# A change to a kernel

A Trainium2 kernel in Tile. Each change is traced through the code before it is run; then its result is given, and at the end why.

## The inputs

From the reference program:

~~~python
D_MODEL = 1024
BATCH = 1
SEQ = 2048
DEPTH = 1
DEC_BATCH = 1
DEC_SEQ = 512
PAST_LEN = 128
GRID_W = 64
D_MIX = D_MODEL
N_MIXERS = 4
GROUP_W = D_MIX // N_MIXERS
HEAD_DIM = 64
GROUP_HEADS = GROUP_W // HEAD_DIM
EPS = 1e-6
SGU_CHUNK = 128
DN_HEADS = GROUP_HEADS
DN_DK = HEAD_DIM
DN_DV = HEAD_DIM
DN_CHUNK = 64
CONV_K = 5
DN_CONV_CH = DN_HEADS * (2 * DN_DK + DN_DV)
ATT_HEADS = GROUP_HEADS
ATT_KV_HEADS = 2
ATT_QBLOCK = 128
ROPE_THETA = 10000.0
ROPE_AXIS_DIM = HEAD_DIM // 2
ROPE_FREQS = ROPE_AXIS_DIM // 2
POOL_WINDOWS = (2, 4, 8, 16)
POOL_GROUP = GROUP_W // len(POOL_WINDOWS)
IN_WIDTHS = (
    GROUP_W, GROUP_W, GROUP_W,
    DN_HEADS * DN_DK, DN_HEADS * DN_DK, DN_HEADS * DN_DV,
    DN_HEADS * DN_DV, 2 * DN_HEADS, 2 * DN_HEADS,
    ATT_HEADS * HEAD_DIM, ATT_KV_HEADS * HEAD_DIM,
    ATT_KV_HEADS * HEAD_DIM, ATT_HEADS * HEAD_DIM,
    GROUP_W, GROUP_W,
)
IN_COLS = sum(IN_WIDTHS)
kernel_name = "hybrid_parallel_group_encoder"
~~~

The reference program's inputs, by name, type and shape:

~~~text
x_prompt: float32 [1, 2048, 1024]
x_sample: float32 [1, 512, 1024]
norm_w: float32 [1, 1024]
w_in: float32 [1, 1024, 3088]
sgu_w: float32 [1, 4, 128, 128]
sgu_b: float32 [1, 4, 128]
conv_w: float32 [1, 5, 768]
a_log: float32 [1, 2, 4]
dt_bias: float32 [1, 2, 4]
dn_norm_w: float32 [1, 64]
q_norm_w: float32 [1, 64]
k_norm_w: float32 [1, 64]
pool_w: float32 [1, 4, 64, 64]
pool_scale: float32 [1, 256]
w_out: float32 [1, 1024, 1024]
~~~

## The kernel

This version passes the check below. Parts that the changes do not touch are left out, as marked.

~~~python
from contextlib import ExitStack
import concourse.bass as bass
import concourse.tile as tile
from concourse import mybir
from concourse._compat import with_exitstack
F32 = mybir.dt.float32
F16 = mybir.dt.float16
I32 = mybir.dt.int32
AF = mybir.ActivationFunctionType
ALU = mybir.AluOpType
AX = mybir.AxisListType
PSUM = bass.MemoryType.PSUM
# ... lines 13 to 20 left out
EARLY = 4
# ... lines 22 to 37 left out
class Trunk:
# ... lines 39 to 44 left out
        self.I, self.O = ins, outs
# ... lines 46 to 48 left out
        self.NB, self.NT = self.T // 512, self.T // 128
        self.seqs = [(0, NP), (NP, NS)]
        self.first = {s // 512 for s, n in self.seqs}
        self.last = {(s + n) // 512 - 1 for s, n in self.seqs}
    def rsqrt_pool(self, pool, y, x, shape, tag):
        G, V = self.nc.gpsimd, self.nc.vector
        t = pool.tile(shape, F32, tag=tag + "_t", name=tag + "_t", bufs=2)
        V.tensor_scalar(y.bitcast(I32), x.bitcast(I32), -0.5, MAGIC, op0=ALU.mult, op1=ALU.add)
        for _ in range(3):
# ... lines 58 to 62 left out
        V = self.nc.vector
        t = pool.tile(shape, F32, tag=tag + "_t", name=tag + "_t", bufs=2)
        V.tensor_scalar(y.bitcast(I32), x.bitcast(I32), -0.5, MAGIC, op0=ALU.mult, op1=ALU.add)
        for _ in range(3):
# ... lines 67 to 70 left out
    def pool(self, ctx, name, bufs=1, side="left"):
        p = ctx.enter_context(self.tc.tile_pool(name=name, bufs=bufs, side=side, reuse_waits="tile"))
        self.pools.append((name, p))
        return p
    def split3(self, parts, x, V=None):
        V = V or self.nc.vector
        for i, p in enumerate(parts):
            V.tensor_copy(p, x)
            if i < 2:
                V.tensor_tensor(x, x, p, op=ALU.subtract)
    def bank(self, tag, shape, name):
# ... lines 82 to 94 stand in the diff
        return self.st.tile([128, 8, 128], F32, tag="wst", name="wst")
    def split_w_sb(self, t, w):
        nc = self.nc
        nc.scalar.activation(t[:, 0], w, AF.Copy, scale=WS)
        nc.vector.scalar_tensor_tensor(t[:, 1], w, WS, t[:, 0], op0=ALU.mult, op1=ALU.subtract)
    def mm_fm(self, ps, w, x):
        *_, last = self.mm_parts(ps, w, x)
        return last
# ... lines 103 to 110 stand in the diff
            for p, v in zip(ps, w):
                for i, (a, b) in enumerate(((0, 0), (1, 0), (0, 1))):
                    mm = self.nc.tensor.matmul(p, v[:, a, k, :], x[k][:, b, :], start=k + i == 0, stop=k == 7 and i == 2)
            if mid and k == MID:
                mid(mm.ins)
        return mm.ins
    def consts(self, ctx):
        tc, nc, I = self.tc, self.nc, self.I
        self.cp = cp = self.pool(ctx, "const")
        self.nw = cp.tile([128, 8], F32, name="nw")
        self.ident = cp.tile([128, 128], F32, name="ident")
        self.ps = ctx.enter_context(tc.tile_pool(name="psum", bufs=1, space=PSUM))
# ... lines 123 to 140 stand in the diff
        self.LCJ = cp.tile([128, NT, 8], F32, name="lcj")
        self.C16 = cp.tile([128, NT, 3, 8], F16, name="c16")
        self.EG = [cp.tile([128, NT, 4], F32, name=f"eg{i}") for i in range(2)]
        self.NEG = [cp.tile([128, NT, 4], F32, name=f"neg{i}") for i in range(2)]
        self.KDS = [cp.tile([128, NT, 4], F32, name=f"kds{i}") for i in range(2)]
        self.EGT = cp.tile([128, NT, 8], F32, name="egt")
        self.RQK = cp.tile([128, NT, 8], F32, name="rqk")
    def load(self, name, shape, src=None, pool=None):
        t = (pool or self.cp).tile(shape, F32, tag=name, name=name)
        self.nc.sync.dma_start(t, self.I[name] if src is None else src)
        return t
    def late_consts(self, p):
        nc, I, cp = self.nc, self.I, self.cp
# ... lines 154 to 163 left out
        self.id16 = cp.tile([128, 128], F16, name="id16")
        nc.vector.tensor_copy(self.id16, self.ident)
        self.dnw = cp.tile([128, 1], F32, name="dnw")
        for i in range(2):
            nc.sync.dma_start(self.dnw[i * 64:i * 64 + 64, :], I["dn_norm_w"].rearrange("(p o) -> p o", o=1))
        self.mc = [load("mcf", [128, 128]), load("mcb", [128, 128])]
        self.sel = cp.tile([24, 8], F16, name="sel")
        nc.gpsimd.dma_start(self.sel, I["sel"])
    def phase1(self):
        tc, nc, I = self.tc, self.nc, self.I
        V, A, G, PE = nc.vector, nc.scalar, nc.gpsimd, nc.tensor
        NB = self.NB
        with ExitStack() as ctx:
            P = lambda n, b: self.pool(ctx, n, b, "right")
            xp, ho, sp, rp = P("x1", 5), P("h1o", 1), P("s1", 2), P("raw", 2)
            wp, he, ep, gp = P("w1", 1), P("h1e", 1), P("e1", 2), P("gt", 1)
            W, C = {}, {}
# ... lines 181 to 189 stand in the diff
                nc.sync.dma_start(sgu, I["sguT"])
                C["b"] = sgb = gp.tile([128, 2, 128], F32, name="sgb")
                for h in range(4):
                    nc.sync.dma_start(sgb[(h % 2) * 64:(h % 2) * 64 + 64, h // 2, :],
                                      I["sgu_b"][h:h + 1, :].to_broadcast([64, 128]))
            raws, sums = {}, {}
            def row_sums(b):
                ss = sums[b] = sp.tile([128, 4], F32, tag="ssx", name="ssx")
                for tt in range(4):
                    t0 = b * 512 + tt * 128
                    xm = sp.tile([128, 1024], F32, tag="xm", name="xm")
                    nc.sync.dma_start(xm, I["x"][t0:t0 + 128, :])
                    A.activation(xm, xm, AF.Square, accum_out=ss[:, tt:tt + 1])
            def load_x(b):
                xt = []
                def load_xt(k):
                    if b == 0 and k > 4:
                        xk = ep.tile([128, 512], F32, tag="cv", name="xt") if k < 7 else \
                            ep.tile([128, 512], F32, tag="sq", name="xt", bufs=1)
                    else:
                        xk = xp.tile([128, 512], F32, tag="xt", name="xt")
# ... lines 211 to 241 left out
                r = sp.tile([128, 4], F32, tag="rx", name="rx")
                self.rsqrt(sp, r, ss, [128, 4], "rx")
                rb = self.bank("D", [128, 512], "rb")
# ... lines 245 to 258 stand in the diff
                raw = raws[b]
                sq_ps = self.bank("C", [128, 4, 4], "ssps")
                vs, keys = [], []
                for ct in range(6):
                    cv = ep.tile([128, 512], F32, tag="cv", name="cv")
                    if CVA:
                        A.activation(cv, raw[:, ct, 0:512], AF.Copy, scale=self.convw[:, ct, 0:1])
                    else:
                        V.tensor_scalar(cv, raw[:, ct, 0:512], self.convw[:, ct, 0:1], None, op0=ALU.mult)
                    for i in range(1, 5):
                        V.scalar_tensor_tensor(cv, raw[:, ct, i:i + 512], self.convw[:, ct, i:i + 1], cv,
                                               op0=ALU.mult, op1=ALU.add)
                    if ct < 4:
                        s, pair = 1 - ct // 2, ct % 2
                        dst = cv if s else ep.tile([128, 512], F32, tag=f"k{pair}", name="k", bufs=1)
                        A.activation(dst, cv, AF.Silu)
                        if not s:
                            keys.append(dst)
                        hl = ep.tile([128, 2, 512], F16, tag="hl", name="hl")
                        A.activation(hl[:, 0], dst, AF.Copy, scale=KSC)
                        V.scalar_tensor_tensor(hl[:, 1], dst, KSC, hl[:, 0], op0=ALU.mult, op1=ALU.subtract)
# ... lines 280 to 286 stand in the diff
                        sq = ep.tile([128, 512], F32, tag="sq", name="sq", bufs=1)
                        A.activation(sq, dst, AF.Square)
                        for tt in range(4):
                            PE.matmul(sq_ps[:, tt, pair:pair + 3:2], sq[:, tt * 128:(tt + 1) * 128],
                                      self.ones2, start=True, stop=True)
                    else:
                        v = ep.tile([128, 512], F32, tag=f"v{ct}", name="v", bufs=1)
                        C["silu"] = A.activation(v, cv, AF.Silu).ins
                        vs.append(v)
                x8 = ep.tile([128, 4, 8], F32, tag="x8", name="x8")
                V.tensor_scalar(x8[:, :, 4:8], sq_ps, EPS, None, op0=ALU.add)
                kv = ep.tile([128, 4, 2, 4, 64], F32, tag="kv", name="kv", bufs=1)
# ... lines 299 to 323 left out
                for tt in range(4):
                    if tt % 2 == 0:
                        tp = turn(tt // 2, vs)
# ... lines 327 to 333 stand in the diff
                for ct in range(6):
                    acc = self.bank("P", [128, 512], "acc")
                    self.mm_fm(acc, get_w(ct), xs)
                    A.activation(raw[:, ct, 2:514], acc, AF.Copy, scale=IWS)
# ... lines 338 to 346 left out
            def tmajor(b, xs):
                w = get_w("tm")
                av = ep.tile([128, 4, 256], F32, tag="av", name="av", bufs=1)
# ... lines 350 to 352 left out
                for tt in range(4):
                    t = b * 4 + tt
                    acc = self.bank("P", [128, 512], "acct")
# ... lines 356 to 362 stand in the diff
                    cv3 = acc[:, 256:384].rearrange("p (k d) -> p k d", k=2)
                    A.activation(vt[:, tt, :, 0:64], cv3, AF.Copy, scale=IWS)
                    V.scalar_tensor_tensor(vt[:, tt, :, 65:129], cv3, IWS, vt[:, tt, :, 0:64],
                                           op0=ALU.mult, op1=ALU.subtract)
                    A.activation(self.BA[:, t, :], acc[:, 384:400], AF.Copy, scale=IWS)
                nc.sync.dma_start(self.VT[b], vt.rearrange("p t k d -> p t (k d)"))
                sq = sp.tile([128, 16, 64], F32, tag="xm", name="sqa")
                A.activation(sq.rearrange("p a d -> p (a d)"), av.rearrange("p a d -> p (a d)"), AF.Square)
# ... lines 371 to 389 left out
            self.BA = gp.tile([128, self.NT, 16], F32, name="ba")
# ... lines 391 to 394 left out
            early = ho.tile([128, 2, 8, 512], F16, tag="xs", name="early").bitcast(F32).rearrange(
                "p a k (j c) -> p (a k j c)", c=128).rearrange("p (n k c) -> p n k c", n=4, k=8)
# ... lines 397 to 403 left out
            for b in range(NB):
                xs = nxt
# ... lines 406 to 410 left out
                av = tmajor(b, xs)
# ... lines 412 to 416 left out
    def gates(self, p):
        tc, nc, I = self.tc, self.nc, self.I
        V, A, G, PE = nc.vector, nc.scalar, nc.gpsimd, nc.tensor
# ... lines 420 to 431 left out
        V.tensor_scalar(b, b, 1.0, None, op0=ALU.add)
# ... lines 433 to 435 left out
        V.tensor_tensor(xa, al, bc(dt), op=ALU.add)
        V.scalar_tensor_tensor(e, xa, -1.0, xa, op0=ALU.mult, op1=ALU.min)
        A.activation(e, e, AF.Exp)
        V.tensor_scalar(u, e, 1.0, None, op0=ALU.add)
        A.activation(l, u, AF.Ln)
        V.scalar_tensor_tensor(u, u, -1.0, e, op0=ALU.add, op1=ALU.subtract)
        V.tensor_tensor(l, l, u, op=ALU.subtract)
        V.scalar_tensor_tensor(l, xa, 0.0, l, op0=ALU.max, op1=ALU.add)
# ... lines 444 to 447 left out
        V.tensor_tensor(rk2, rk, rk, op=ALU.mult)
# ... lines 449 to 473 left out
    SRC = ("bz0", "bz1", "QA", "QB", "C", "D", "cz0", "cz1", "dz0", "dz1", "au0", "au1", "az0", "az1")
    def fold(self):
        nc, I, G, PE, A = self.nc, self.I, self.nc.gpsimd, self.nc.tensor, self.nc.scalar
# ... lines 477 to 484 left out
    def weights(self, *names):
        nc, I, PE, A = self.nc, self.I, self.nc.tensor, self.nc.scalar
        off, src = 0, {}
        for n in self.SRC:
            wd = 64 if n in "CD" else 128
# ... lines 490 to 493 left out
        for n in names:
            self.W2[n] = self.wp.tile([128, 2, 8, 128], F16, tag=f"w2_{self.nw2 % 5}", name="w2")
            self.nw2 += 1
            w = self.stage()
            if n in fold:
                ct, cs, cd = fold[n]
                dxt = self.stage().rearrange("p a b -> p (a b)")
                nc.sync.dma_start(dxt, I["wdxT"][ct * 128:ct * 128 + 128, :])
                m = cs.stop - cs.start
                for kh in range(2):
                    fp = self.bank("F", [128, 4, 128], "foldp")
                    for k in range(4):
                        PE.matmul(fp[:, k, 0:m], dxt[:, (kh * 4 + k) * 128:(kh * 4 + k) * 128 + 128], self.bd[:, ct, cs],
                                  start=True, stop=True)
# ... lines 508 to 514 stand in the diff
        V, A, G, PE = nc.vector, nc.scalar, nc.gpsimd, nc.tensor
        NB, W = self.NB, self.W2
        if "qw" not in vars(self):
            wp = self.wp
            self.qw = qw = wp.tile([128, 4], F32, name="qw")
            nc.sync.dma_start(qw, I["qkw"])
            V.tensor_scalar(qw[:, 0:2], qw[:, 0:2], 0.125 * IWS, None, op0=ALU.mult)
            V.tensor_scalar(qw[0:64, 3:4], qw[0:64, 3:4], -1.0, None, op0=ALU.mult)
            self.pedge = wp.tile([128, 2, 2, 8], F32, name="pedge")
            nc.sync.dma_start(self.pedge, I["pedge"])
            self.pinv = wp.tile([128, 2], F32, name="pinv")
            nc.sync.dma_start(self.pinv, I["pinv"])
            self.rexp, self.blk = [], wp.tile([128, 8], F32, name="blk")
            nc.sync.dma_start(self.blk, I["blk"])
            for h in (4, 2):
                self.rexp.append(wp.tile([3 * h, 128], F16, name=f"rexp{h}"))
# ... lines 531 to 543 left out
        def gate(n, xs, dst, tags, acc=None):
            if acc is None:
                acc = self.bank(tags, [128, 512], "accz")
# ... lines 547 to 599 left out
        def pool_ready(b, f):
# ... lines 601 to 606 left out
                G.tensor_copy(before[:, 520:528], raw[:, 8:16])
                pool_block(b - 1, f)
            if b in self.last:
# ... lines 610 to 623 stand in the diff
            V.tensor_tensor(t[1], c, cs[:, 1], op=ALU.mult)
            V.tensor_tensor(a, a, cs[:, 0], op=ALU.mult)
            V.tensor_tensor(c, c, cs[:, 0], op=ALU.mult)
            V.tensor_tensor(a, a, t[1], op=ALU.subtract)
            V.tensor_tensor(c, c, t[0], op=ALU.add)
        def finish_q(b, q, rt):
# ... lines 630 to 634 left out
            for i in range(2):
                A.activation(s[:, 0, i], q[i], AF.Copy)
                V.tensor_tensor(s[:, 1, i], q[i], s[:, 0, i], op=ALU.subtract)
            store_qk(self.QS[b], s)
        def rope_k(kt, ks, cs):
            V.scalar_tensor_tensor(kt, kt, qw[:, 2:3], cs[:, 0], op0=ALU.mult, op1=ALU.mult)
            V.scalar_tensor_tensor(ks, ks, qw[:, 3:4], cs[:, 1], op0=ALU.mult, op1=ALU.mult)
            G.tensor_tensor(kt, kt, ks, op=ALU.add)
        def finish_k(b, kt, rt):
            s = ep.tile([128, 2, 2, 512], F16, tag="qk16", name="k16", bufs=1)[:, :, 0:1]
            with urgent():
                rb = norm_spread(rt, 2)
# ... lines 647 to 653 stand in the diff
                    late.pop(0)()
        urgent = lambda: tc.high_priority(offset=URG)
# ... lines 656 to 665 stand in the diff
            xs = xs or load_xs(b)
            for n in names:
                if n[0] in "bc":
                    z = tmp512("zz", ZT)
                    yield from gate(n, xs, z, tags)
                    nc.sync.dma_start(self.SZ[b]["bc".index(n[0]) * 2 + int(n[2])], z)
# ... lines 672 to 679 left out
                if n[0] == "a":
                    acc = self.bank(tags, [128, 512], "accu")
# ... lines 682 to 692 left out
        def chain(sq, h, finish):
            st = {}
# ... lines 695 to 701 left out
        for b in range(NB if stop is None else stop):
# ... lines 703 to 706 left out
            xs = load_xs(b)
            tags = tags_of(b)
            lo, hi = slice(0, 64), slice(64, 128)
            def col(n):
                acc = self.bank(tags, [128, 512], "accq")
# ... lines 712 to 716 left out
            if "QA" in names:
                q = [ep.tile([128, 512], F32, tag=f"q{i}", name="q", bufs=1) for i in range(2)]
                sqs = []
                for i, n in enumerate(("QA", "QB")):
                    acc, mm = col(n)
# ... lines 722 to 728 left out
            if "E" in names:
                acc, mm = col("E")
# ... lines 731 to 734 left out
            if "C" in names:
                kt, ks = [ep.tile([128, 512], F32, tag=f"k{i}", name="k", bufs=1) for i in range(2)]
                raw = new_raw(b, 0)
                ac, ad = (self.bank(tags, [128, 512], "accq") for _ in range(2))
                mm = self.mm_fm2((ac, ad), (W["C"], W["D"]), xs, later)
# ... lines 740 to 756 left out
    def phase3(self, kp, ap, wp, ep, e5, rest, post):
        tc, nc, I = self.tc, self.nc, self.I
        V, A, G, PE, NB = nc.vector, nc.scalar, nc.gpsimd, nc.tensor, self.NB
        if True:
# ... lines 761 to 777 left out
            def row_max(seq, b, h):
                s0, n, KA, KB, vt = seq
# ... lines 780 to 782 left out
                mm = ap.tile([128, 4, nsc], F32, tag="mm", name="mm")
# ... lines 784 to 798 left out
            def attn(seq, b, h, nxt):
                s0, n, KA, KB, vt = seq
                nst, kv = n // 128, h // 2
# ... lines 802 to 805 left out
                O = self.bank("O", [128, 4, 65], "O")
                for st in range(nst):
# ... lines 808 to 818 left out
                    for qt in range(4):
                        q = slice(qt * 128, qt * 128 + 128)
                        for i, (w, a, z) in enumerate(((0, 0, 65), (0, 65, 129), (1, 0, 65))):
                            mm = PE.matmul(O[:, qt, 0:z - a], p[:, w, q], v[:, a:z], start=st == 0 and qt == 0 and i == 0,
# ... lines 823 to 840 left out
            def outproj(b):
# ... lines 842 to 847 left out
                def units():
                    for tt in range(4):
# ... lines 850 to 865 left out
                        dst = self.O[0][t0:t0 + 128, :] if t0 < self.NP else self.O[1][t0 - self.NP:t0 - self.NP + 128, :]
# ... lines 867 to 883 left out
            def load_kv(s0, n):
                KA, KB = [], []
                vt = kp.tile([128, n // 512, 4, 2, 130], F16, tag=f"vt{s0}", name="vt3")
                for b in range(n // 512):
                    nc.sync.dma_start(vt[:, b].rearrange("p t k d -> p t (k d)"), self.VT[s0 // 512 + b])
                for kv in range(2):
# ... lines 890 to 901 stand in the diff
            work = []
            for s0, n in self.seqs:
                if True:
                    seq = load_kv(s0, n)
                work += [(seq, b, h) for b in range(s0 // 512, (s0 + n) // 512) for h in range(4)]
            with tc.high_priority(offset=2000000):
                for _ in row_max(*work[0]):
# ... lines 909 to 919 left out
    def run(self):
        tc = self.tc
        self.ropeng = tc.nc.gpsimd
        with ExitStack() as ctx:
            self.consts(ctx)
            self.st = self.pool(ctx, "wst", 2, "right")
            with ExitStack() as c1:
# ... lines 927 to 929 left out
                with ExitStack() as c2:
# ... lines 931 to 942 left out
                    wp = self.pool(c1, "wo")
# ... lines 944 to 954 left out
                self.phase3(kp, ap, wp, e3, lambda: self.pool(c1, "e5"), rest(), lambda b: post(po, b))
    def front(self, dp, dq):
        nc = self.nc
        V, A, G, PE = nc.vector, nc.scalar, nc.gpsimd, nc.tensor
        TTs = [dp.tile([128, 8, 128], F32, name=f"tt{d}") for d in range(2)]
        Tns = [dp.tile([128, 8, 64], F32, name=f"tn{d}") for d in range(2)]
        for x in TTs + Tns:
            G.memset(x, 0.0)
        done, st = [], {}
        def pre(t):
# ... lines 965 to 980 stand in the diff
                PE.matmul(gp, self.id16, self.neg[d].unsqueeze(1).to_broadcast([128, 4, 128]), start=True, stop=False,
                          skip_group_check=True)
                dt = dq.tile([128, 4, 128], F32, tag="dt", name="dt", bufs=3)
                for u in range(4):
                    PE.matmul(gp[:, u, :], self.sel[:, d * 4 + u:d * 4 + u + 1].to_broadcast([24, 128]), ct,
# ... lines 986 to 988 left out
                dts.append(dt)
            for d in range(2):
                nls.append(dp.tile([128, 4, 128], F32, tag="nl", name="nl", bufs=8 + 2 * EARLY))
            for par in range(2):
                kk = self.bank(grp, [128, 2, 2, 128], "kk")
                for pr in range(2):
                    for x in (kx, ky):
                        PE.matmul(kk[:, pr].rearrange("p s f -> p (s f)"), kx[:, par * 2 + pr, 0, :],
                                  x[:, par * 2 + pr].rearrange("p s f -> p (s f)"), start=x is kx, stop=x is ky)
                us = slice(par * 2, par * 2 + 2)
                for d in range(2):
                    V.scalar_tensor_tensor(nls[d][:, us, :], kk[:, :, 0, :], -1.0 / KSC ** 2, dts[d][:, us, :],
# ... lines 1001 to 1021 stand in the diff
            b = tds[0][0] // 4
            done.append(b)
            nf = dp.tile([128, 1056], F32, tag="lnl", name="lnl", bufs=1)
            xf = dp.tile([128, 1056], F32, tag="lx", name="lx", bufs=1)
# ... lines 1026 to 1028 left out
            nl, xt, nh, xh = sq(nf), sq(xf), halves(nf), halves(xf)
            nc.sync.dma_start(nf[:, 0:1024], self.DG[b])
            G.memset(xf, 0.0)
            G.memset(xf[:, 0:1024:33], 1.0)
            def dot(out, x, y, shape):
# ... lines 1034 to 1040 left out
            z = xt[:, 0:16, 16:32]
            for k in range(0, 16, 4):
                dot(z[:, k:k + 4, :], nl[:, 16:32, k:16].unsqueeze(1), xt[:, k:k + 4, k:16].unsqueeze(2), [128, 4, 16, 16 - k])
            for k in range(12, -4, -4):
                w = xt[:, 16:20 + k, 16 + k:20 + k].rearrange("p b a -> p a b")
                dot(z[:, :, k:k + 4], w.unsqueeze(1), z[:, :, 0:k + 4].unsqueeze(2), [128, 16, 4, k + 4])
            nc.sync.dma_start(self.XL[b], xf[:, 0:1024])
        def levels(t):
            nls = [[st.pop((t + j, d)) for j in range(2)] for d in range(2)]
# ... lines 1050 to 1062 stand in the diff
                    for B in range(4):
                        r = slice(B * 32, B * 32 + 32)
                        A.activation(TT[r, :, r], d32[r], AF.Copy)
                else:
                    tnd = d32
                    for B in range(4):
                        r = slice(B * 32, B * 32 + 32)
                        V.transpose(TT[r, :, r], d32[r])
                for j in range(2):
                    B = 2 * d + j
                    r = slice(B * 32, B * 32 + 32)
                    A.activation(Tn[r, :, j * 32:j * 32 + 32], tnd[r], AF.Copy)
# ... lines 1075 to 1097 left out
            for d, H, pr, sr in halves:
                if H == d:
                    c0 = pr.start - d * 64
# ... lines 1101 to 1104 left out
            z2p = self.bank("CE", [128, 8, 64], "z2p")
            z2 = dp.tile([128, 8, 64], F32, tag="z", name="z2", bufs=2)
            for u in range(8):
                for d, Pr, Sr in ends:
                    PE.matmul(z2p[Sr, u, :], at(d, u, Pr, Sr), Tns[d][Pr, u, :], start=True, stop=True,
                              tile_position=(Pr.start, Sr.start))
            A.activation(z2, z2p, AF.Copy)
            t2p = self.bank("CE", [128, 8, 64], "t2p")
            for u in range(8):
                for d, Pr, Sr in ends:
                    PE.matmul(t2p[Pr, u, :], z2[Sr, u, :], TTs[d][Sr, u, Sr], start=True, stop=True,
                              tile_position=(Sr.start, Pr.start))
# ... lines 1117 to 1127 stand in the diff
        V, A, G, PE = nc.vector, nc.scalar, nc.gpsimd, nc.tensor
        S = {}
# ... lines 1130 to 1143 stand in the diff
                            kds.unsqueeze(3).to_broadcast([128, 4, 2, 64]), op=ALU.mult)
            G.tensor_tensor(kv[:, 0], kv[:, 0], kds.to_broadcast([128, 4, 64]), op=ALU.mult)
            G.tensor_tensor(k16[:, 1], kv[:, 0].unsqueeze(2).to_broadcast([128, 4, 2, 64]), k16[:, 0], op=ALU.subtract)
            s = S.get((seq, d))
            up = self.bank("D", [128, 512], "up")
            ks = up.rearrange("p (q h d) -> p q h d", q=2, h=4)
            o = dp.tile([128, 4, 64], F32, tag="o", name="o", bufs=3)
            PAIRS = ((0, 0), (0, 1), (1, 0))
            each = lambda x: x.unsqueeze(2).to_broadcast([128, 4, 64])
            if s is None:
                S[seq, d] = dp.tile([128, 4, 64], F32, tag=f"S{seq}{d}", name="S", bufs=1)
# ... lines 1155 to 1170 left out
            av, su = ks[:, 0], ks[:, 1]
# ... lines 1172 to 1230 left out
        for q, (s0, n) in enumerate(self.seqs):
# ... lines 1232 to 1269 left out
def host_arrays(np, inp):
    g = {k: np.asarray(v) for k, v in inp.items()}
    xp, xs = g["x_prompt"][0], g["x_sample"][0]
    NP, NS = xp.shape[0], xs.shape[0]
    x = np.concatenate([xp, xs], 0)
    w = g["w_in"][0]
    names = ["au", "av", "az", "bq", "bk", "bv", "bz", "bb", "ba", "cq", "ck", "cv", "cz", "dx", "dz"]
    widths = [256, 256, 256, 256, 256, 256, 256, 8, 8, 256, 128, 128, 256, 256, 256]
    W, o = {}, 0
    for n, wd in zip(names, widths):
        W[n] = w[:, o:o + wd]
# ... lines 1281 to 1288 stand in the diff
    out["sguT"] = g["sgu_w"][0].transpose(2, 0, 1)
    out["sgu_b"] = g["sgu_b"][0]
    out["ident"] = np.eye(128, dtype=np.float32)
    o2 = np.zeros((128, 2), np.float32)
# ... lines 1293 to 1295 left out
    l, i = np.arange(128)[:, None], np.arange(128)[None, :]
    f4 = np.float32
    out["mgf"], out["mgb"] = (l <= i).astype(f4), (l >= i).astype(f4)
    out["mcf"], out["mcb"] = out["mgf"] - (l <= 63).astype(f4), out["mgb"] - (l >= 64).astype(f4)
    out["lgf"], out["lgb"] = (l > i).astype(f4), (l < i).astype(f4)
    out["negf"], out["negb"] = -60000.0 * (l > i).astype(f4), -60000.0 * (l < i).astype(f4)
    out["dt_bias"], out["a_log"] = g["dt_bias"][0].reshape(8), g["a_log"][0].reshape(8)
# ... lines 1303 to 1309 stand in the diff
    wcol = lambda v, part: v[qx(part) % 64]
    k0, k1 = (wcol(kn, i)[:64] for i in range(2))
    out["qkw"] = np.stack([wcol(qn, 0), wcol(qn, 1), np.concatenate([k0, k1]), np.concatenate([k1, k0])], 1)
    win = np.repeat(np.array([2, 4, 8, 16]), 64).reshape(2, 128)
    out["pinv"] = (1.0 / win).T.astype(f4)
    t = np.arange(8)[None, None, :]
    left = win[:, :, None] / (np.minimum(t, win[:, :, None] // 2) + win[:, :, None] // 2)
    right = win[:, :, None] / (np.minimum(8 - t, win[:, :, None] // 2) + win[:, :, None] // 2)
    out["pedge"] = np.stack([left, right], 2).transpose(1, 0, 2, 3).astype(f4)
    blk = np.zeros((128, 8), f4)
# ... lines 1320 to 1349 left out
~~~

## The check

Each version is built for the chip and then run in the instruction-level simulator with its race detector on. The run must end, and the outputs must be finite and agree with the reference within bounds. A version can fail by a data race, a semaphore race, a deadlock, NaN or inf, wrong values, a read of memory that it has not written, or a refusal by the build. The simulator fills memory that was never written with NaN and refuses most reads of bytes that still belong to an earlier tile. Tile gives a tile its slot at its first write; tiles of one tag take their slots in the order in which the code first writes them, while other ready work may be reordered; a deadlock over slots is found when the kernel is built. The race detector takes semaphore waits and drains, with what follows from them, as order. Queue order serves between TensorE's matmuls and transposes, except in the row-tile case below; on another engine it does not order a compute instruction's write after an earlier compute instruction's read, whatever the distance. It also counts as data races, when nothing orders them, two engines on one PSUM bank and 32-partition quadrant, reads included; two matmuls from different row tiles of one tiling mode into one bank and quadrant; and two Pool instructions in which different Q7 cores both read or both write the same 16 partitions, the cores being counted from each operand's start partition. A wait on an engine's compute instruction covers its earlier compute instructions. Most reads of SBUF or PSUM bytes last written under another tensor's name are refused, padding included.

## Change 1, to the kernel above

~~~diff
--- before.py
+++ after.py
@@ -82,13 +82,15 @@
         g = self.BANKS[tag]
         self.turn[tag] = self.turn.get(tag, -1) + 1
         return self.ps.tile(shape, F32, tag=g[self.turn[tag] % len(g)], name=name, bufs=1)
-    def split_w(self, pool, src, cols, tag, stage=None):
+    def packed(self, w, src, o, n):
+        self.nc.sync.dma_start(w[:, :, :n], src[:, 8 * o:8 * (o + n)].rearrange("p (k c) -> p k c", k=8))
+    def split_w(self, pool, src, o, cols, tag, stage=None):
         nc = self.nc
         t = pool.tile([128, 2, 8, cols], F16, tag=tag, name=tag)
         for c in range(0, cols, 128):
             n = min(128, cols - c)
             w = self.stage() if stage is None else stage
-            nc.sync.dma_start(w[:, :, :n], src[:, c:c + n].rearrange("(k p) c -> p k c", p=128))
+            self.packed(w, src, o + c, n)
             self.split_w_sb(t[:, :, :, c:c + n], w[:, :, :n])
         return t
     def stage(self):
@@ -103,8 +105,8 @@
     def mm_parts(self, ps, w, x):
         for k in range(8):
             for i, (a, b) in enumerate(((0, 0), (1, 0), (0, 1))):
-                xk = x[k][:, b, :] if isinstance(x, list) else x[:, b, k, :]
-                mm = self.nc.tensor.matmul(ps, w[:, a, k, :], xk, start=k + i == 0, stop=k == 7 and i == 2)
+                xk = x[k] if isinstance(x, list) else x[:, k]
+                mm = self.nc.tensor.matmul(ps, w[:, a, k, :], xk[:, b, :], start=k + i == 0, stop=k == 7 and i == 2)
             yield mm.ins
     def mm_fm2(self, ps, w, x, mid=None):
         for k in range(8):
@@ -123,18 +125,16 @@
         self.dram = ctx.enter_context(tc.tile_pool(name="dram", bufs=1, space=DRAM))
         NB, NT = self.NB, self.NT
         d = self.dram
-        self.XS = [d.tile([128, 2, 8, 512], F16, name=f"xs{b}") for b in range(NB)]
-        self.KX = [d.tile([4, 3, 64, 4, 2, 128], F16, name=f"kx{b}") for b in range(NB)]
-        self.KV = [d.tile([4, 128, 512], F32, name=f"kv{b}") for b in range(NB)]
+        self.XS = [d.tile([128, 8, 2, 512], F16, name=f"xs{b}") for b in range(NB)]
+        self.KXV = [d.tile([4, 192, 2048], F16, name=f"kxv{b}") for b in range(NB)]
         self.MIX = [[d.tile([128, 2, 512], F16, name=f"mix{b}_{f}") for f in range(8)] for b in range(NB)]
         self.DG = [d.tile([128, 1024], F32, name=f"dg{b}") for b in range(NB)]
         self.XL = [d.tile([128, 1024], F32, name=f"xl{b}") for b in range(NB)]
         self.OD = [d.tile([128, 4, 256], F32, name=f"od{b}") for b in range(NB)]
-        self.AT = [[d.tile([128, 2, 512], F16, name=f"at{t}_{i}") for i in range(2)] for t in range(NT)]
+        self.ATT = [[d.tile([2, 128, 2, 1024], F16, name=f"att{t}_{i}") for i in range(2)] for t in range(NT // 2)]
         self.SZ = [[d.tile([128, 512], F32, name=f"sz{b}_{f}") for f in range(4)] for b in range(NB)]
         self.QS = [d.tile([2, 4, 64, 512], F16, name=f"qs{b}") for b in range(NB)]
-        self.KS = [d.tile([2, 2, 64, 512], F16, name=f"ks{b}") for b in range(NB)]
-        self.TT = [[d.tile([128, 2, 512], F16, name=f"tt{t}_{i}") for i in range(2)] for t in range(NT)]
+        self.KS = [d.tile([2, 2, 64, n], F16, name=f"ks{s0}") for s0, n in self.seqs]
         self.DIF = [[d.tile([128, 512], F32, name=f"dif{b}_{f}") for f in range(2)] for b in range(NB)]
         self.MXD = [[d.tile([128, 512], F32, name=f"mxd{b}_{f}") for f in range(2)] for b in range(NB)]
         self.VT = [d.tile([128, 4, 260], F16, name=f"vt{b}") for b in range(NB)]
@@ -181,9 +181,9 @@
             def get_w(c, stage=None):
                 if c not in W:
                     if c == "tm":
-                        W[c] = self.split_w(wp, I["wtm"], 400, "wtm")
+                        W[c] = self.split_w(wp, I["wtm"], 0, 400, "wtm")
                     else:
-                        W[c] = self.split_w(wp, I["wg1"][:, c * 128:(c + 1) * 128], 128, f"w1_{c}", stage)
+                        W[c] = self.split_w(wp, I["wg1"], c * 128, 128, f"w1_{c}", stage)
                 return W[c]
             def sgu_consts():
                 C["w"] = sgu = gp.tile([128, 4, 128], F32, name="sgu")
@@ -245,14 +245,14 @@
                 for tt in range(4):
                     PE.matmul(rb[:, tt * 128:(tt + 1) * 128], r[:, tt:tt + 1].to_broadcast([128, 128]),
                               self.ident, start=True, stop=True)
-                xs = (ho if b % 2 else he).tile([128, 2, 8, 512], F16, tag="xs", name="xs")
+                xs = (ho if b % 2 else he).tile([128, 8, 2, 512], F16, tag="xs", name="xs")
                 for k in range(8):
                     stt = V.scalar_tensor_tensor(xt[k], xt[k], self.nw[:, k:k + 1], rb,
                                                  op0=ALU.mult, op1=ALU.mult)
-                    act = A.activation(xs[:, 0, k, :], xt[k], AF.Copy)
+                    act = A.activation(xs[:, k, 0, :], xt[k], AF.Copy)
                     if k == 3:
                         C["stt"], C["act"] = stt.ins, act.ins
-                    (V if b == 0 and k % 2 else G).tensor_tensor(xs[:, 1, k, :], xt[k], xs[:, 0, k, :], op=ALU.subtract)
+                    (V if b == 0 and k % 2 else G).tensor_tensor(xs[:, k, 1, :], xt[k], xs[:, k, 0, :], op=ALU.subtract)
                 nc.sync.dma_start(self.XS[b], xs)
                 return xs
             def conv(b):
@@ -280,7 +280,8 @@
                         for par in range(2):
                             rows = slice(par * 64, par * 64 + 64)
                             for p in range(3):
-                                nc.sync.dma_start(self.KX[b][:, p, :, par * 2 + pair, s, :].rearrange("t d f -> d t f"),
+                                c0 = ((par * 2 + pair) * 2 + s) * 128
+                                nc.sync.dma_start(self.KXV[b][:, p * 64:p * 64 + 64, c0:c0 + 128].rearrange("t d f -> d t f"),
                                                   hl[rows, p % 2].rearrange("d (t f) -> d t f", t=4))
                         if not s:
                             continue
@@ -327,7 +328,8 @@
                     V.tensor_tensor(heads(kv[:, tt, 1]), turned(tp[:, tt % 2]),
                                     vsc[:, tt, :].rearrange("p (a b) -> p a b", a=2).unsqueeze(3).to_broadcast([128, 2, 2, 64]),
                                     op=ALU.mult)
-                nc.sync.dma_start(self.KV[b].rearrange("t p c -> p t c"), kv.rearrange("p t s h d -> p t (s h d)"))
+                nc.sync.dma_start(self.KXV[b][:, 0:128, 1024:2048].rearrange("t p c -> p t c"),
+                                  kv.rearrange("p t s h d -> p (t s h d)").bitcast(F16).rearrange("p (t c) -> p t c", t=4))
             def qkv(b, xs):
                 raw = rp.tile([128, 6, 516], F32, tag="raw", name="raw")
                 raws[b] = raw
@@ -356,7 +358,7 @@
                     n = 0
                     for k in range(8):
                         for a, c in ((0, 0), (0, 1), (1, 0)):
-                            PE.matmul(acc[:, 0:400], xs[:, a, k, tt * 128:(tt + 1) * 128], w[:, c, k, :],
+                            PE.matmul(acc[:, 0:400], xs[:, k, a, tt * 128:(tt + 1) * 128], w[:, c, k, :],
                                       start=n == 0, stop=n == 23)
                             n += 1
                     A.activation(av[:, tt, :], acc[:, 0:256], AF.Copy, scale=IWS)
@@ -508,7 +510,7 @@
                     A.activation(w[:, kh * 4:kh * 4 + 4, cd], fp[:, :, 0:m], AF.Copy)
             if n in src:
                 o, wd = src[n]
-                nc.sync.dma_start(w[:, :, 0:wd], I["wg2"][:, o:o + wd].rearrange("(k p) c -> p k c", p=128))
+                self.packed(w, I["wg2"], o, wd)
             self.split_w_sb(self.W2[n], w)
     def phase2(self, names, ep, shared, stop=None):
         tc, nc, I = self.tc, self.nc, self.I
@@ -610,14 +612,9 @@
                 G.memset(raw[:, 520:528], 0.0)
                 pool_block(b, f)
         def store_qk(dst, s):
-            if s.shape[2] == 2:
-                for half in range(2):
-                    for hl in range(2):
-                        nc.sync.dma_start(dst[hl, :, half * 32:half * 32 + 32, :], s[:, hl, half, :])
-            else:
-                for half in range(2):
-                    for hl in range(2):
-                        nc.sync.dma_start(dst[hl, :, half * 32:half * 32 + 32, :], s[half * 64:half * 64 + 64, hl, 0, :])
+            for half in range(2):
+                for hl in range(2):
+                    nc.sync.dma_start(dst[hl, :, half * 32:half * 32 + 32, :], s[:, hl, half, :])
         def rope_q(a, c, cs):
             t = [tmp512("rt", RT) for _ in range(2)]
             V.tensor_tensor(t[0], a, cs[:, 1], op=ALU.mult)
@@ -647,7 +644,11 @@
                 V.tensor_tensor(kt, kt, rb, op=ALU.mult)
             A.activation(s[:, 0, 0], kt, AF.Copy)
             G.tensor_tensor(s[:, 1, 0], kt, s[:, 0, 0], op=ALU.subtract)
-            store_qk(self.KS[b], s)
+            i = sum(b * 512 >= s0 + n for s0, n in self.seqs)
+            c = b * 512 - self.seqs[i][0]
+            for half in range(2):
+                for hl in range(2):
+                    nc.sync.dma_start(self.KS[i][:, hl, half * 32:half * 32 + 32, c:c + 512], s[half * 64:half * 64 + 64, hl, 0, :])
         def later(ins):
             if late:
                 with tc.issue_after(ins):
@@ -656,10 +657,10 @@
         late = self.late
         def load_xs(b):
             xs = []
-            for k in range(8):
-                x = self.xp.tile([128, 2, 512], F16, tag="xs2", name="xs2", bufs=8)
-                nc.sync.dma_start(x, self.XS[b][:, :, k, :])
-                xs.append(x)
+            for k in range(0, 8, 2):
+                x = self.xp.tile([128, 2, 2, 512], F16, tag="xs2", name="xs2", bufs=4)
+                nc.sync.dma_start(x, self.XS[b][:, k:k + 2])
+                xs += [x[:, 0], x[:, 1]]
             return xs
         def gates(b, xs=None):
             tags = tags_of(b)
@@ -890,12 +891,9 @@
                     ka = kp.tile([128, n], F16, tag=f"ka{s0}{kv}", name="ka")
                     kb = kp.tile([65, n], F16, tag=f"kb{s0}{kv}", name="kb")
                     (V if KBV else G).memset(kb[64:65, :], 1.0)
-                    for b in range(n // 512):
-                        kd = self.KS[s0 // 512 + b]
-                        c = slice(b * 512, b * 512 + 512)
-                        for hl in range(2):
-                            nc.sync.dma_start(ka[hl * 64:hl * 64 + 64, c], kd[hl, kv])
-                        nc.sync.dma_start(kb[0:64, c], kd[0, kv])
+                    kd = self.KS[self.seqs.index((s0, n))][kv]
+                    nc.sync.dma_start(ka, kd.rearrange("i d t -> (i d) t"))
+                    nc.sync.dma_start(kb[0:64], kd[0])
                     KA.append(ka)
                     KB.append(kb)
                 return s0, n, KA, KB, vt
@@ -965,16 +963,11 @@
             grp = "B" if done else "B0"
             kx, ky = [dq.tile([128, 4, 2, 128], F16, tag=f"kx{i}", name="kx", bufs=2) for i in range(2)]
             for i, x in enumerate((kx, ky)):
-                nc.sync.dma_start(x.rearrange("p h s f -> p (h s f)"),
-                                  self.KX[t // 4][t % 4, i:i + 2].rearrange("p d h s f -> (p d) (h s f)"))
-            if t % 4 == 0:
-                ctp = self.bank(grp, [128, 512], "ctp")
-                for i in range(4):
-                    PE.matmul(ctp[0:24, i * 128:i * 128 + 128], self.C16[:, t + i].rearrange("p k c -> p (k c)"), self.id16,
-                              start=True, stop=True)
-                st["ct"] = dq.tile([24, 512], F16, tag="ct", name="ct", bufs=1)
-                A.activation(st["ct"], ctp[0:24, :], AF.Copy)
-            ct = st["ct"][:, t % 4 * 128:t % 4 * 128 + 128]
+                nc.sync.dma_start(x.rearrange("p h s f -> p (h s f)"), self.KXV[t // 4][t % 4, i * 64:i * 64 + 128, 0:1024])
+            ctp = self.bank(grp, [128, 128], "ctp")
+            PE.matmul(ctp[0:24], self.C16[:, t].rearrange("p k c -> p (k c)"), self.id16, start=True, stop=True)
+            ct = dq.tile([24, 128], F16, tag="ct", name="ct", bufs=1)
+            A.activation(ct, ctp[0:24], AF.Copy)
             dts, nls = [], []
             for d in range(2):
                 gp = self.bank(grp, [128, 4, 128], "gp")
@@ -1001,21 +994,27 @@
                                            op0=ALU.mult, op1=ALU.mult)
                     V.scalar_tensor_tensor(dts[d][:, us, :], kk[:, :, 1, :], 1.0 / KSC ** 2, dts[d][:, us, :],
                                            op0=ALU.mult, op1=ALU.mult)
+            if t % 2 == 0:
+                st["dg"] = dq.tile([128, 2, 2, 4, 32], F32, tag="dg", name="dg", bufs=1)
+            dg = st["dg"][:, :, t % 2]
             for d in range(2):
                 nl = nls[d]
-                dg = dq.tile([128, 4, 32], F32, tag="dg", name="dg", bufs=2)
                 for B in range(4):
                     r = slice(B * 32, B * 32 + 32)
                     if d == 0:
-                        V.transpose(dg[r], nl[r, :, r])
+                        V.transpose(dg[r, d], nl[r, :, r])
                     else:
-                        A.activation(dg[r], nl[r, :, r], AF.Copy)
-                l0 = (t % 4 * 2 + d) * 16
-                nc.sync.dma_start(self.DG[t // 4][l0:l0 + 16].rearrange("(u b) (r c) -> (b r) u c", u=4, r=32), dg)
+                        A.activation(dg[r, d], nl[r, :, r], AF.Copy)
+            if t % 2:
+                l0 = t // 2 % 2 * 64
+                nc.sync.dma_start(self.DG[t // 4][l0:l0 + 64].rearrange("(v b) (r c) -> (b r) v c", b=4, r=32),
+                                  st["dg"].rearrange("p d j u c -> p (d j u) c"))
+            for d in range(2):
+                nl = nls[d]
                 at = dq.tile([128, 2, 512], F16, tag="at16", name="at16", bufs=2)
                 A.activation(at[:, 0], dts[d].rearrange("p u f -> p (u f)"), AF.Copy)
                 G.tensor_tensor(at[:, 1], dts[d].rearrange("p u f -> p (u f)"), at[:, 0], op=ALU.subtract)
-                nc.sync.dma_start(self.AT[t][d], at)
+                nc.sync.dma_start(self.ATT[t // 2][d][t % 2, :, 0], at.rearrange("p i c -> p (i c)"))
                 st[t, d] = nl
         def lanes(tds):
             L = len(tds) * 16
@@ -1050,13 +1049,13 @@
             at = lambda d, j, rows, cols: nls[d][j // 4][rows, j % 4, cols]
             both = range(2)
             tnds = []
+            d32s = dp.tile([128, 2, 8, 32], F32, tag="d32", name="d32", bufs=1)
+            l0 = t // 2 % 2 * 64
+            nc.sync.dma_start(d32s.rearrange("p d v r -> p (d v) r"),
+                              self.XL[t // 4][l0:l0 + 64].rearrange("(v b) (c r) -> (b c) v r", b=4, c=32))
             for d in both:
                 TT, Tn = TTs[d], Tns[d]
-                d32 = dp.tile([128, 8, 32], F32, tag=f"d32{d}", name="d32", bufs=1)
-                for j in range(2):
-                    l0 = ((t + j) % 4 * 2 + d) * 16
-                    nc.sync.dma_start(d32[:, j * 4:j * 4 + 4], self.XL[t // 4][l0:l0 + 16].rearrange(
-                        "(u b) (c r) -> (b c) u r", u=4, c=32))
+                d32 = d32s[:, d]
                 if d == 0:
                     tnd = dp.tile([128, 8, 32], F32, tag="tnd", name="tnd", bufs=1)
                     V.transpose(tnd.rearrange("p u r -> p (u r)"), d32.rearrange("p u r -> p (u r)"))
@@ -1117,11 +1116,12 @@
             for d, Pr, Sr in ends:
                 TT = TTs[d]
                 A.activation(TT[Pr, :, Sr], t2p[Pr], AF.Copy)
-                t16 = dp.tile([128, 2, 8, 128], F16, tag="tt16", name="tt16", bufs=1)
-                A.activation(t16[:, 0], TT, AF.Copy)
-                (G if d else V).tensor_tensor(t16[:, 1], TT, t16[:, 0], op=ALU.subtract)
-                for j in range(2):
-                    nc.sync.dma_start(self.TT[t + j][d], t16[:, :, j * 4:j * 4 + 4].rearrange("p i u f -> p i (u f)"))
+                t16 = dp.tile([128, 2, 2, 512], F16, tag="tt16", name="tt16", bufs=1)
+                TTj = TT.rearrange("p (j u) f -> p j (u f)", j=2)
+                A.activation(t16[:, :, 0], TTj, AF.Copy)
+                (G if d else V).tensor_tensor(t16[:, :, 1], TTj, t16[:, :, 0], op=ALU.subtract)
+                nc.sync.dma_start(self.ATT[t // 2][d][:, :, 1].rearrange("j p c -> p j c"),
+                                  t16.rearrange("p j i f -> p j (i f)"))
         return pre, lanes, levels
     def recurrence(self, dp):
         nc = self.nc
@@ -1130,14 +1130,13 @@
         done = {}
         def rec(t, d, seq):
             b, tt = t // 4, t % 4
-            kx = dp.tile([128, 4, 2, 128], F16, tag="kx3", name="kx3", bufs=2)
-            nc.sync.dma_start(kx.rearrange("p h s f -> p (h s f)"),
-                              self.KX[b][tt, 0:2].rearrange("p d h s f -> (p d) (h s f)"))
-            kv = dp.tile([128, 2, 4, 64], F32, tag="kv2", name="kv2", bufs=2)
-            nc.sync.dma_start(kv.rearrange("p s h d -> p (s h d)"), self.KV[b][tt])
-            at, TT = [dp.tile([128, 2, 4, 128], F16, tag=n, name=n, bufs=2) for n in ("at2", "tt2")]
-            nc.sync.dma_start(at.rearrange("p i u f -> p i (u f)"), self.AT[t][d])
-            nc.sync.dma_start(TT.rearrange("p i u f -> p i (u f)"), self.TT[t][d])
+            kxv = dp.tile([128, 2048], F16, tag="kxv", name="kxv", bufs=2)
+            nc.sync.dma_start(kxv, self.KXV[b][tt, 0:128])
+            kx = kxv[:, 0:1024].rearrange("p (h s f) -> p h s f", h=4, s=2)
+            kv = kxv.bitcast(F32)[:, 512:1024].rearrange("p (s h d) -> p s h d", s=2, h=4)
+            att = dp.tile([128, 2, 2, 4, 128], F16, tag="att", name="att", bufs=2)
+            nc.sync.dma_start(att.rearrange("p a i u f -> p a (i u f)"), self.ATT[t // 2][d][t % 2])
+            at, TT = att[:, 0], att[:, 1]
             kds = self.KDS[d][:, t, :].unsqueeze(2)
             k16 = dp.tile([128, 2, 4, 2, 64], F16, tag="kd16", name="kd16", bufs=2)
             G.tensor_tensor(k16[:, 0], kv[:, 0].unsqueeze(2).to_broadcast([128, 4, 2, 64]),
@@ -1281,8 +1280,11 @@
         o += wd
     ph = np.concatenate([np.arange(64) + 64 * h for h in (0, 2, 1, 3)])
     out = {"x": x, "xT": x.T, "norm_w": g["norm_w"][0]}
-    out["wg1"] = np.concatenate([W["bq"][:, ph], W["bk"][:, ph], W["bv"][:, ph]], 1)
-    out["wtm"] = np.concatenate([W["av"], W["cv"], W["bb"], W["ba"]], 1)
+    def packed(w, widths):
+        o = np.cumsum([0] + widths)
+        return np.concatenate([w[:, a:b].reshape(8, 128, b - a).transpose(1, 0, 2).reshape(128, -1) for a, b in zip(o, o[1:])], 1)
+    out["wg1"] = packed(np.concatenate([W["bq"][:, ph], W["bk"][:, ph], W["bv"][:, ph]], 1), [128] * 6)
+    out["wtm"] = packed(np.concatenate([W["av"], W["cv"], W["bb"], W["ba"]], 1), [128, 128, 128, 16])
     cw = g["conv_w"][0]
     cw = np.concatenate([cw[:, i * 256:(i + 1) * 256][:, ph] for i in range(3)], 1)
     out["convw"] = cw.T.reshape(6, 128, 5).transpose(1, 0, 2)
@@ -1303,7 +1305,7 @@
     out["dn_norm_w"] = g["dn_norm_w"][0]
     qx = lambda part: np.concatenate([h * 64 + a * 32 + part * 16 + np.arange(16) for h in range(4) for a in range(2)])
     cat = [W["bz"], W["cq"][:, qx(0)], W["cq"][:, qx(1)], W["ck"][:, qx(0)[:64]], W["ck"][:, qx(1)[:64]], W["cz"], W["dz"], W["au"], W["az"]]
-    out["wg2"] = np.concatenate(cat, 1)
+    out["wg2"] = packed(np.concatenate(cat, 1), [64 if n in "CD" else 128 for n in Trunk.SRC])
     out["wdxT"] = W["dx"].T
     out["pool_w"], out["pool_scale"] = g["pool_w"][0], g["pool_scale"][0]
     qn, kn = g["q_norm_w"][0], g["k_norm_w"][0]
~~~

### Trace

1. Hunks in order.
   - `packed` and `split_w`: weight loads from host-packed `wg1`, `wtm`, `wg2`.
   - `mm_parts`: k before hi/lo.
   - DRAM tiles: `XS` axes swapped, `KXV` replaces `KX` and `KV`, `ATT` replaces `AT` and `TT`, `KS` is per sequence.
   - `get_w`: passes an offset.
   - `load_x`, `tmajor`: `xs` is [128,8,2,512].
   - `conv`: key and kv stores go to `KXV`.
   - `weights`: uses `packed`.
   - `store_qk`, `finish_k`, `load_kv`: K store and load.
   - `load_xs`: pairs, tag `xs2`, bufs 4.
   - `pre`: per-t `ctp` and `ct`, one `dg` per pair of t, `at` to `ATT`.
   - `levels`: one `d32`, `t16` reordered.
   - `rec`: tags `kxv` and `att`.
   - `host_arrays`: packing.

2. Packed weights. Host block [a,b) becomes `reshape(8,128,b-a).transpose(1,0,2).reshape(128,-1)`: row p holds k major, c minor, starting at column 8a. The kernel reads `src[:, 8*o:8*(o+n)]` with k=8. For `wg1` c=5: o=640, columns 5120 to 6144, the sixth block. For `wtm` the chunks are 0, 128, 256, 384 with n=128,128,128,16, against widths [128,128,128,16]; the last reads 3072 to 3200, the end. For `wg2`, `64 if n in "CD"` matches `wd` in `weights`; "QA" is not a substring of "CD". The concatenation gives bz 256, QA 128, QB 128, C 64, D 64, then four of 256, which follows `SRC`. The accumulation of `off` is left out. Offsets agree wherever it is the running sum of `wd`.

3. The `xs` layout. Writers use `xs[:, k, 0, :]` and `xs[:, k, 1, :]`; `mm_parts` takes `x[:, k]` then `[:, b, :]`; `tmajor` takes `xs[:, k, a, ...]`. `XS[b][:, k:k+2]` is [128,2,2,512], equal to the new `xs2` tile. The list holds `x[:, 0], x[:, 1]`, each [128,2,512], so `mm_fm2`'s `x[k][:, b, :]` stays valid. Bytes: 4 x 4096 equals 8 x 2048. The `early` tile keeps [128,2,8,512], the same 16384 bytes under tag `xs`.

4. Can four paired slots deadlock where eight single ones did not? A load takes all four, as before it took all eight. The next load's pair 0 waits for readers of k=0 and k=1, and those matmuls sit together in k order. A new cycle would need, on TensorE, the next block's product of the even k of a pair ahead of this block's product of the odd k, such as k=0 ahead of k=1. The printed column passes trace all eight k of a block before any product of the next block. Nothing shown makes a cycle.

5. `KXV` keys. The old index (h,s,f) with h=par*2+pair gives column (h*2+s)*128+f, which is `c0`; row p*64+d covers p=0..2. First: par=0, pair=0, s=0 gives c0=0. Last: par=1, pair=1, s=1 gives 896. `pre` reads rows 0 to 128 and 64 to 192, columns 0 to 1024, all written. Rows 128 to 192 of columns 1024 to 2048 are never written; `rec` reads only rows 0 to 128. Closed.

6. `KXV` kv half. The tile is 2048 fp32 per partition, seen as 4096 F16, t=4 by 1024, into columns 1024 to 2048. `rec` views `kxv` as 1024 fp32 and takes 512 to 1024: bytes 2048 to 4096, the same. `G.tensor_tensor(kv[:, 0], ...)` writes in place through that view, still the bytes of `kxv`; `rsqrt` already writes `y.bitcast(I32)` and reads through the other dtype, so one tile under two dtypes keeps its name.

7. Is moving fp32 bytes as F16 a value change? Source and destination dtype are both F16, so no cast is requested, and a plain DMA copies bytes. Still, the low half of an fp32 word can look like an F16 NaN, for about one word in 32. The high half cannot for moderate values, since it would need an fp32 exponent of 248 or more. No compute instruction reads those bytes as F16: PE uses columns 0 to 1024 and Pool uses the fp32 view. Whether a finiteness check looks at a DMA's own elements is not shown; that remains a risk and not a finding.

8. K. `s[half*64:half*64+64, hl, 0, :]` has partitions kv*32+d; the destination `KS[i][:, hl, half*32:half*32+32, c:c+512]` is [2,32,512], kv first. `i` counts sequences that end at or before b*512, so the first block of the second sequence gets i=1, c=0. Loading `kd = KS[...][kv]` gives [2,64,n]; "(i d) t" merges with stride n, hi in rows 0 to 64 and lo in 64 to 128, as before. `kb[0:64]` takes hi, and row 64 keeps its memset.

9. `ctp`. The lhsT is `C16[:, t]`, 24 columns; the output is [24,128]; ACT copies it to `ct` of 256 bytes. With bufs=1, the next `ct` write waits for this t's `gp` matmuls, which do not depend on it. Each t takes a fifth turn of the group, but ACT frees that bank after one copy and nothing holds it. No loop of waits results.

10. `dg` lanes. The old lane was (t%4*2+d)*16+u*4+b; the new one is (t//2%2)*64+(d*8+j*4+u)*4+b. For t=0, d=1, u=0 the lane moves from 16 to 32. Does the reader follow? `levels` loads `XL[l0:l0+64]` into (d v), v=j*4+u, the same order. `lanes` loads all 128 lanes as independent partitions, and d=0 is already transposed, so lanes are uniform in the printed lines. (b c) merges: b stride 1024 = 32 x 32. `dg[r, d]` is [32,4,32], contiguous, with the same partitions as `nl[r]`.

11. Is `st["dg"]` complete at its store? Even t writes j=0, odd t writes j=1 and then stores, both d inside. This needs t even directly before t odd; the caller is left out, and the old `st["ct"]`, set at `t % 4 == 0`, already required grouped order. Bufs=1: the next even t's first write waits for the DMA, which needs only transposes and copies. `nl` has 16 slots, while a block needs 8. Space: `dg` goes from 1024 to 2048 bytes and `ct` from 1024 to 256; net 256 bytes.

12. `ATT`. `pre` writes `[t % 2, :, 0]`, 1024 wide as (i c). `levels` writes `[:, :, 1]` as (p j c) from `t16` [128,j,i,512], whose `t16[:, :, 0]` and `TTj` are both [128,2,512]. `rec` reads [128,2,1024] into `att`, a=0 `at`, a=1 `TT`. Both writers precede the read in the dependencies on one DRAM tile. Slot bytes match: 4096 against 2 x 2048 for `att`, and likewise for `kxv`.

13. Weighing. Every renamed buffer has writers and readers with matching indices; no unordered access or unwritten byte came out. The riskiest new access is `kxv.bitcast(F32)[:, 512:1024]`, closed by the store that puts `kv`'s bytes at F16 columns 1024 to 2048. The remaining doubt is F16 patterns in fp32 bytes and the unseen caller of `pre`. The expectation is a pass.

Verdict before the run: it passes the check (chance of passing: 73 in 100).

### Result

The version produced NaN or inf.

~~~text
NonfiniteError: kv_1149 has 8139 nan elements, 1.5523910522460938%
~~~

## Trying a fix

Step 7 left this open. The DMA storing `kv` reads 128 x 4096 = 524288 elements as F16; 8139 over that is the printed 1.5523910522460938%, near half of its one in 32. `rec` repeats the slip loading `kxv`. Both need F32 transport, so `KXV` becomes F32.

~~~diff
--- before.py
+++ after.py
@@ -127,5 +127,5 @@
         d = self.dram
         self.XS = [d.tile([128, 8, 2, 512], F16, name=f"xs{b}") for b in range(NB)]
-        self.KXV = [d.tile([4, 192, 2048], F16, name=f"kxv{b}") for b in range(NB)]
+        self.KXV = [d.tile([4, 192, 1024], F32, name=f"kxv{b}") for b in range(NB)]
         self.MIX = [[d.tile([128, 2, 512], F16, name=f"mix{b}_{f}") for f in range(8)] for b in range(NB)]
         self.DG = [d.tile([128, 1024], F32, name=f"dg{b}") for b in range(NB)]
@@ -281,7 +281,7 @@
                             rows = slice(par * 64, par * 64 + 64)
                             for p in range(3):
-                                c0 = ((par * 2 + pair) * 2 + s) * 128
-                                nc.sync.dma_start(self.KXV[b][:, p * 64:p * 64 + 64, c0:c0 + 128].rearrange("t d f -> d t f"),
-                                                  hl[rows, p % 2].rearrange("d (t f) -> d t f", t=4))
+                                c0 = ((par * 2 + pair) * 2 + s) * 64
+                                nc.sync.dma_start(self.KXV[b][:, p * 64:p * 64 + 64, c0:c0 + 64].rearrange("t d f -> d t f"),
+                                                  hl.bitcast(F32)[rows, p % 2].rearrange("d (t f) -> d t f", t=4))
                         if not s:
                             continue
@@ -329,6 +329,6 @@
                                     vsc[:, tt, :].rearrange("p (a b) -> p a b", a=2).unsqueeze(3).to_broadcast([128, 2, 2, 64]),
                                     op=ALU.mult)
-                nc.sync.dma_start(self.KXV[b][:, 0:128, 1024:2048].rearrange("t p c -> p t c"),
-                                  kv.rearrange("p t s h d -> p (t s h d)").bitcast(F16).rearrange("p (t c) -> p t c", t=4))
+                nc.sync.dma_start(self.KXV[b][:, 0:128, 512:1024].rearrange("t p c -> p t c"),
+                                  kv.rearrange("p t s h d -> p t (s h d)"))
             def qkv(b, xs):
                 raw = rp.tile([128, 6, 516], F32, tag="raw", name="raw")
@@ -964,5 +964,6 @@
             kx, ky = [dq.tile([128, 4, 2, 128], F16, tag=f"kx{i}", name="kx", bufs=2) for i in range(2)]
             for i, x in enumerate((kx, ky)):
-                nc.sync.dma_start(x.rearrange("p h s f -> p (h s f)"), self.KXV[t // 4][t % 4, i * 64:i * 64 + 128, 0:1024])
+                nc.sync.dma_start(x.bitcast(F32).rearrange("p h s f -> p (h s f)"),
+                                  self.KXV[t // 4][t % 4, i * 64:i * 64 + 128, 0:512])
             ctp = self.bank(grp, [128, 128], "ctp")
             PE.matmul(ctp[0:24], self.C16[:, t].rearrange("p k c -> p (k c)"), self.id16, start=True, stop=True)
@@ -1131,8 +1132,8 @@
         def rec(t, d, seq):
             b, tt = t // 4, t % 4
-            kxv = dp.tile([128, 2048], F16, tag="kxv", name="kxv", bufs=2)
+            kxv = dp.tile([128, 1024], F32, tag="kxv", name="kxv", bufs=2)
             nc.sync.dma_start(kxv, self.KXV[b][tt, 0:128])
-            kx = kxv[:, 0:1024].rearrange("p (h s f) -> p h s f", h=4, s=2)
-            kv = kxv.bitcast(F32)[:, 512:1024].rearrange("p (s h d) -> p s h d", s=2, h=4)
+            kx = kxv.bitcast(F16)[:, 0:1024].rearrange("p (h s f) -> p h s f", h=4, s=2)
+            kv = kxv[:, 512:1024].rearrange("p (s h d) -> p s h d", s=2, h=4)
             att = dp.tile([128, 2, 2, 4, 128], F16, tag="att", name="att", bufs=2)
             nc.sync.dma_start(att.rearrange("p a i u f -> p a (i u f)"), self.ATT[t // 2][d][t % 2])
~~~

An F32 NaN or inf needs bits 14 to 7 of its high half set, which means an F16 exponent of 31; finite key pairs therefore stay finite as F32. All DMAs on `KXV` now use F32, with byte offsets and slot sizes unchanged. Whole-tile bitcasts follow `early`. The new risks are a finiteness check over the whole `kxv` tile when `kx` is read as F16, and a fault elsewhere in the change that this one hid. Chance of passing: 80 in 100.

The patched version passed the check.

The pass bears out the reading of the message. The patch quiets the check: on a chip, where it was not run, the same bytes would go to the same places. It gives up no merged transfer. The retyped load in `rec` and the F32 views on the key DMAs passed only together with the `kv` store, so none is proven alone. Keeping `KXV` F16 and viewing it as F32 at each DMA is another place, untried.

## Why change 1 failed

The rule comes from the message: the check tests a DMA's elements in the dtype of its access, even for a copy. The old `KV` was F32, which protected `kv`. The values are sound. The Trainium skill's DMA page ties a cast to differing dtypes and calls the default op memcpy; here both sides are F16, so only the checker objects.

The trace in hindsight. Step 7 reached the place and worked out the rate, then set it aside: "Whether a finiteness check looks at a DMA's own elements is not shown". It rested on no compute instruction reading those bytes as F16. The check's text lists "NaN or inf" apart from "wrong values" among the ways to fail. The printed source is an F16 view of 262,144 fp32 words, and at that rate NaN patterns among their low halves are practically certain, so the doubt deserved the first rank.

Step 6 leaned on `rsqrt`'s `bitcast(I32)`. For the tile's name that holds, but an integer view has no NaN patterns, so the precedent says nothing about finiteness under an F16 view. Step 13 then named the fp32 view in `rec` as riskiest and called it closed by the very store that fails. Steps 5 and 6 hold on where the bytes lie, and the patched version keeps that layout.

To carry over. When data is moved through a view of another float dtype, ask whether its bytes can form NaN or inf there, as the low halves of fp32 words can in F16: this simulator checks a DMA's elements in the view's dtype, although a same-dtype copy, float32r apart, only moves bytes.
